# A change to a kernel

A Trainium2 kernel in raw Bass. Each change is traced through the code before it is run; then its result is given, and at the end why.

## The inputs

From the reference program:

~~~python
D_MODEL = 1024
BATCH = 1
SEQ = 512
DEPTH = 1
GRID_W = 64
CTX_LEN = 256
HEAD_DIM = 64
ATT_W = D_MODEL // 2
NA_HEADS = ATT_W // HEAD_DIM
NA_ROWS_MAX = 8
NA_COLS = 16
NA_QCOLS = 16
SG_W = D_MODEL // 4
SG_GROUPS = 4
SG_CHUNK = 128
CV_W = D_MODEL // 4
CV_GROUPS = 4
CV_KERNEL = 31
MIX_W = ATT_W + SG_W + CV_W
N_IN = 3 * ATT_W + 2 * SG_W + 2 * CV_W
D_FF = 256 * ((8 * D_MODEL // 3 + 255) // 256)
FFN_KERNEL = 3
EPS = 1e-6
NEG_INF = -1e30
ATT_HEADS = 8
ATT_WIDTH = ATT_HEADS * HEAD_DIM
CONV_GROUPS = 8
CONV_WIDTH = D_MODEL - ATT_WIDTH
CONV_K = 3
FFN_CONV_K = 3
D_FF_2 = 2816
Q_BLOCK = 128
RMS_EPS = 1e-6
IN_COLS = 3 * ATT_WIDTH + 3 * CONV_WIDTH + 2 * D_MODEL
IN_SPLITS = (ATT_WIDTH, 2 * ATT_WIDTH, 3 * ATT_WIDTH,
             3 * ATT_WIDTH + CONV_WIDTH, 3 * ATT_WIDTH + 2 * CONV_WIDTH,
             3 * ATT_WIDTH + 3 * CONV_WIDTH, 3 * ATT_WIDTH + 3 * CONV_WIDTH + D_MODEL)
_drawn_inputs = setup_inputs
def setup_inputs(seed=0):
    out = dict(first_inputs(seed))
    for name, value in second_inputs(seed + 1).items():
        if name != "x":
            out[name + "_2"] = value
    return out
def setup_inputs(seed=0):
    import zlib
    import numpy as np
    out = dict(_drawn_inputs(seed))
    spreads = {}
    factors = {'norm1_g': 2.992,
     'na_rpb': 4.91,
     'sg_norm_g': 6.116,
     'sg_norm_b': 8.0,
     'sg_b': 3.152,
     'cv_b': 8.0,
     'cv_norm_g': 18.297,
     'cv_norm_b': 40.027,
     'ffn_conv_b': 21.477,
     'norm2_g': 6.006}
    for name, (base, spread) in spreads.items():
        noise = np.random.default_rng([zlib.crc32(name.encode()), seed]).standard_normal(out[name].shape)
        drawn = base * np.exp(spread * noise) if base else spread * noise
        out[name] = __import__('jax').numpy.asarray(drawn.astype(out[name].dtype))
    for name, factor in factors.items():
        out[name] = (out[name] * factor).astype(out[name].dtype)
    return out
~~~

## The kernel

This version passes the check below. Parts that the changes do not touch are left out, as marked.

~~~python
from contextlib import ExitStack
import numpy as np
import concourse.bass as bass
from concourse import mybir
from concourse.alu_op_type import AluOpType as ALU
F32 = mybir.dt.float32
F32R = mybir.dt.float32r
ACT = mybir.ActivationFunctionType
AX = mybir.AxisListType
P = 128
D = 1024
KC = D // P
T = 512
TT = T // P
# ... lines 15 to 18 left out
ATT = HEADS * HD
AC = ATT // P
# ... lines 21 to 27 left out
FC = DFF // P
GRID_W = 64
ROWS = T // GRID_W
WIN = 16
SPAN = 32
GROUP = 8
CBLK = GRID_W // WIN
SPAN_START = [min(max(WIN * b - WIN // 2, 0), GRID_W - SPAN) for b in range(CBLK)]
SPAN_OFFS = sorted({SPAN_START[b] - WIN * b for b in range(CBLK)}, reverse=True)
SCALE = HD ** -0.5
EPS = 1e-6
NEG = -1e30
SLOT = 1024
# ... lines 41 to 53 left out
CONST_SIZES = [
    ("identity", P), ("group_mean", P), ("minus_ones", P), ("minus_tri", P), ("causal_neg", P),
# ... lines 56 to 58 left out
_at = 0
for _name, _n in CONST_SIZES:
    CONSTS[_name] = (_at, _n)
# ... lines 62 to 67 stand in the diff
OUT_ORDER = [0, 1, 4, 5, 6, 7, 2, 3]
OUT_SPLIT = 5
UP_TURN = 4
EARLY_SLOTS = (0, 1, 2, 3, 4, 5, 0, 1, 2, 3, 0, 1)
ADA_TILES = 8
EARLY_ROWS = KC
ROWS_BEFORE_NORM2 = 3 * KC
BETWEEN = [step for c in range(AC) for step in (("conv", c, 0), ("conv", c, 1), ("gate", 2 * c), ("conv", c, 2), ("gate", 2 * c + 1))]
# ... lines 76 to 79 left out
        self.io, self.load, self.tile_load, self.where, self.first, self.n_rows = io, [], [], [], {}, EARLY_ROWS
# ... lines 81 to 90 left out
        at = 0
# ... lines 92 to 114 left out
    l.tile("last", io["w_out_last"][:, :], OUT_SPLIT * P, 0, OUT_SPLIT)
# ... lines 116 to 147 left out
    fill, turn = [], [0]
# ... lines 149 to 178 left out
    total, done, order, at = sum(w for w, _ in fill), 0.0, [step for _, step in first_of_all], 0
# ... lines 180 to 196 left out
    pairs = AC * CBLK
# ... lines 198 to 209 left out
    order, at = [("between", 0)], 1
# ... lines 211 to 222 left out
def two_blocks(nc, io, out):
    with ExitStack() as whole:
        def sb(stack, name, shape, dt=F32):
            return stack.enter_context(nc.sbuf_tensor(name, shape, dt))
        def semaphore(name):
            return whole.enter_context(nc.semaphore(name))
        x = sb(whole, "x_res", [P, KC, T])
        h_hi = sb(whole, "h_hi", [P, KC, T], F32R)
        h_lo = sb(whole, "h_lo", [P, KC, T], F32R)
        cols = sb(whole, "cols_sb", [P, N_COLUMNS])
        consts = sb(whole, "consts_sb", [P, N_CONSTS])
        ones = sb(whole, "ones", [P, 1])
        mod = sb(whole, "mod", [P, 6 * KC])
        gain = sb(whole, "gain", [P, KC])
        squares = sb(whole, "squares", [P, 2, T])
# ... lines 238 to 243 stand in the diff
        raw = sb(whole, "raw_w", [P, RAW, SLOT])
        w_hi = sb(whole, "w_hi", [P, KEPT, SLOT], F32R)
        w_lo = sb(whole, "w_lo", [P, KEPT, SLOT], F32R)
        silu_c = sb(whole, "silu_c", [P, KC, 2])
        banks = whole.enter_context(nc.psum_tensor("banks", [P, 8, T], F32))
        bank = [banks[:, b, :] for b in range(8)]
        score_banks, turned_banks = banks[:, 0:2, :], banks[:, 2:4, :]
        with ExitStack() as modulated:
            silu_row = sb(modulated, "silu_row", [P, D])
# ... lines 253 to 285 left out
        with ExitStack() as branch:
# ... lines 287 to 291 left out
            with ExitStack() as stick:
# ... lines 293 to 297 left out
                with ExitStack() as undivided:
                    sp = sb(undivided, "sp", [P, STICK, T])
                sp_lo = sb(stick, "sp_lo", [P, STICK, T], F32R)
                minus = sb(stick, "minus", [P, 4 * P], F32R)
            with ExitStack() as merge:
# ... lines 303 to 309 stand in the diff
            y2_buf = sb(ffn2, "y2_buf", [P, KC, T])
        def col(name, i=0):
            at = COLUMNS[name][0] + i
            return cols[:, at:at + 1]
# ... lines 314 to 319 left out
        identity = const("identity")
# ... lines 321 to 325 left out
        sums, means, square_sums, stds, sg_factors = (stats[:, n * TT:(n + 1) * TT] for n in range(5))
        probs, probs_t = (squares, normed), (exact, probs_more)
        ada_sums = cv_scratch[:, :, 0:2 * P]
        factor, factor_ctx = cv_acc[:, 0, :], sg_square[:, :]
# ... lines 330 to 335 left out
            return a.rearrange("p (r g c) -> p r g c", r=ROWS, c=GROUP)
        low, high = slice(0, P // 2), slice(P // 2, P)
# ... lines 338 to 343 stand in the diff
            semaphore(f"in_{n}") for n in ("c", "cols", "consts", "crow", "xc", "sg_small", "vmid", "out"))
        s_bias = [semaphore(f"in_bias{i}") for i in range(2)]
        s_early = [semaphore(f"in_early{i}") for i in range(6)]
        s_x = [semaphore(f"in_x{i}") for i in range(KC // 2)]
        s_raw = [semaphore(f"in_raw{i}") for i in range(RAW)]
        s_hi = semaphore("tile_hi")
        s_lo = semaphore("tile_ready")
        s_used = semaphore("tile_used")
        s_cleared, s_modulation, s_ada_sums, s_selected = (semaphore(n) for n in ("cleared", "ada_tile", "ada_sums", "ada_selected"))
        s_row = semaphore("ada_row")
        s_ones, s_pads, s_silu_c, s_silu_row = (semaphore(n) for n in ("ones", "pads", "silu_c", "silu_row"))
        s_own = semaphore("vector_own")
        s_own_act = semaphore("scalar_own")
        class Count:
            def __init__(self, sem, base):
                self.sem, self.base = sem, base
            def at(self, n):
                return self.sem, self.base + n
            def chunk(self, k):
                return self.base + k + 1
        NORM_COUNTS = {"square": KC, "add": KC - 2, "sum": 1, "root": 1, "factor": 1, "spread": 1}
        norm_sems = [[semaphore(f"norm{i}_{n}") for n in NORM_COUNTS] for i in range(2)]
        norm_base = [[0] * len(NORM_COUNTS) for _ in range(2)]
        class NormSems:
            def __init__(self, at, **others):
                self.square, self.add, self.sum, self.root, self.factor, self.spread = (
                    Count(*of) for of in zip(norm_sems[at], norm_base[at]))
                for i, (n, counted) in enumerate(NORM_COUNTS.items()):
                    norm_base[at][i] += others.get(n, counted)
                self.bank, self.at = NORM_BANKS[at], at * TT
# ... lines 374 to 380 stand in the diff
            def __init__(self, plain, exact, both):
                self.plain, self.exact, self.hi, self.lo = (
                    Count(sem, KC * stages) for sem, stages in zip(input_sems, (plain, exact, both, both)))
        h_one, h_two, h_three, h_four = (InputSems(*n) for n in ((0, 0, 0), (0, 1, 1), (2, 1, 3), (4, 1, 5)))
        h_ctx = InputSems(0, 0, 0)
        h_ctx.plain, h_ctx.exact, h_ctx.hi, h_ctx.lo = (Count(semaphore(f"context_{n}"), 0) for n in ("plain", "exact", "hi", "lo"))
        s_factor, s_factor_ctx, s_xn, s_mods, s_gains, s_mod = (
            semaphore(n) for n in ("factor", "factor_ctx", "x_normed", "mods", "gains", "mod"))
        s_cv_gate, s_cv_in, s_tap_v = (semaphore(n) for n in ("cv_gate", "cv_in", "tap_v"))
        s_gelu_v, s_gelu_u, s_sg_turned, s_sg_copied, s_sg_centred, s_sg_root, s_sg_ready, s_sg_mixed, s_sg_done = (
            semaphore(n) for n in ("gelu_v", "gelu_u", "sg_turned", "sg_copied", "sg_centred", "sg_root", "sg_ready",
                                   "sg_mixed", "sg_done"))
        s_k_sum, s_k, s_v_sum, s_v, s_q = (semaphore(n) for n in ("k_sum", "k", "v_sum", "v", "q"))
        s_scores, s_max, s_exp, s_recip, s_probs, s_over, s_copied, s_values = (
            semaphore(n) for n in ("scores", "max", "exp", "recip", "probs", "over", "copied", "values"))
        s_gmean, s_gsquare, s_gcentred, s_groot, s_gfactor, s_gspread, s_gnorm, s_cv_out = (
            semaphore(n) for n in ("g_mean", "g_square", "g_centred", "g_root", "g_factor", "g_spread", "g_norm", "cv_out"))
        s_att, s_mix_hi, s_mix_lo, s_x1, s_late = (semaphore(n) for n in ("att", "mix_hi", "mix_lo", "x1", "late_out"))
# ... lines 399 to 404 stand in the diff
        s_cc, s_ccx, s_cc_centre, s_ccb, s_cnv_hi, s_cnv_lo, s_att_hi, s_att_lo = (
# ... lines 406 to 425 stand in the diff
        def stick_columns(n, j, t=None):
            b, at = stick_place(n, j)
            return b, slice(at + ((j if t is None else t) - j) * P, at + (TT - j) * P)
        VALUES_BANK, BETWEEN_BANKS = STICK, NORM_BANKS
        HALF = T // 2
        HALVES = [slice(0, HALF), slice(HALF, T)]
        NT = TT // 2
        FINAL_ORDER = (OUT_SPLIT, *range(OUT_SPLIT))
        ADA_BANKS = (4, 5, 4, NORM_BANKS[0])
        LATE_BANKS = (1, 2, 3, 4, 5)
        LAST_TWO = (OUT_SPLIT + 1, OUT_SPLIT + 2)
        TAP_PRODUCTS = 124
        PAIRS = [(c, b) for c in range(AC) for b in range(CBLK)]
        def last_two_bank(n, half):
            return 2 * half + n
# ... lines 441 to 446 stand in the diff
        def tensor_program(e):
            freed = {}
            def free(b):
                if b in freed:
                    e.wait_ge(*freed[b])
            def product(dst, lhs_hi, lhs_lo, rhs_hi, rhs_lo, first, last):
                e.matmul(dst, lhs_hi, rhs_lo, start=first, stop=False)
                e.matmul(dst, lhs_lo, rhs_hi, start=False, stop=False)
# ... lines 455 to 461 stand in the diff
                    hi, lo = tile_of(t + i)
                    for j in range(count):
                        k, w = k0 + j, slice(j * P, (j + 1) * P)
                        if i == 0 and j == 0:
                            free(b)
                        if ready is not None:
                            e.wait_ge(ready, need(k) if need else k + 1)
                        done = product(bank[b][:, :], hi[:, w], lo[:, w], src_hi[:, k, :], src_lo[:, k, :],
# ... lines 470 to 476 left out
            def side_by_side(t, banks, src_hi, src_lo, ready, need=None):
                parts = [tile_of(t + i) for i in range(2)]
                k0, count, _ = loads.where[t]
                for b in banks:
                    free(b)
                for j in range(count):
                    k, w = k0 + j, slice(j * P, (j + 1) * P)
                    e.wait_ge(ready, need(k) if need else k + 1)
                    for (hi, lo), b in zip(parts, banks):
                        done = product(bank[b][:, :], hi[:, w], lo[:, w], src_hi[:, k, :], src_lo[:, k, :], j == 0, j == count - 1)
                        if j == count - 1:
                            done.then_inc(s_used, 1)
            def half_steps(t, b, half, src_hi, src_lo, at=0, order=range(KC), ready=None, need=None, done=None):
                hi, lo = tile_of(t)
                tok = HALVES[half]
                for j, k in enumerate(order):
                    w = slice(j * P, (j + 1) * P)
                    if j == 0 and at == 0:
                        free(b)
                    if ready is not None:
                        e.wait_ge(ready, need(half, k))
                    last = product(bank[b][:, at:at + HALF], hi[:, w], lo[:, w], src_hi[:, k, tok], src_lo[:, k, tok], j == 0, j == KC - 1)
                    if j == KC - 1 and done is not None:
                        last.then_inc(done, 1)
                    yield
            def half_linear(*of, **more):
                for _ in half_steps(*of, **more):
                    pass
            def side_by_side_halves(half, tiles, banks, ready, need, done, between):
                steps = [half_steps(t, b, half, h_hi, h_lo, at=HALF * half, ready=ready, need=need, done=done) for t, b in zip(tiles, banks)]
                for k in range(KC):
                    for block_steps in steps:
                        next(block_steps)
                    if k in between:
                        between[k](1)
                for block_steps in steps:
                    for _ in block_steps:
                        pass
            def sum_over_partitions(b, part, nt, first, last):
                for t in range(nt):
                    done = e.matmul(bank[b][:, t:t + 1], part[:, t * P:(t + 1) * P], ones[:, :], start=(first and t == 0),
                                    stop=(last and t == nt - 1), skip_group_check=True)
                return done
            def norm_sum(n, total, last_part, nt):
                free(n.bank)
                e.wait_ge(s_ones, 1)
                e.wait_ge(*n.add.at(KC - 2))
                sum_over_partitions(n.bank, total, nt, True, False)
                e.wait_ge(*n.square.at(KC))
                sum_over_partitions(n.bank, last_part, nt, False, True).then_inc(n.sum.sem, 1)
# ... lines 527 to 530 left out
            def norm_spread(n, nt):
                e.wait_ge(*n.factor.at(1))
                e.wait_ge(s_consts, 16)
                spread(n.bank, rstd[:, n.at:n.at + nt], nt).then_inc(n.spread.sem, 1)
# ... lines 535 to 779 left out
                hi, lo = tile_of(W["last"])
# ... lines 781 to 942 left out
            def stick_values(c):
# ... lines 944 to 946 left out
                for j in range(TT):
                    for n, part in enumerate((low, high)):
                        h = 2 * c + n
                        b, columns = stick_columns(n, j)
# ... lines 951 to 955 left out
            for kind, *of in STEPS:
# ... lines 957 to 960 left out
                elif kind == "sums":
# ... lines 962 to 964 left out
            for o in range(KC):
                t = W["merge"] + 3 * o
                b = [(turn + 3 * o + n) % 6 for n in range(3)]
                linear(t, 1, b[0], h_hi, h_lo)
                linear(t + 1, 1, b[1], att_hi, att_lo, s_att_lo if o == 0 else None)
                linear(t + 2, 1, b[2], cnv_hi, cnv_lo, s_cnv_lo if o == 0 else None)
# ... lines 971 to 1002 stand in the diff
            for o in range(KC - 1):
                b = (turn + o) % 6
                linear(W["down2"] + 3 * o, 3, b, a2_hi, a2_lo, s_a2_lo.sem if o == 0 else None, s_a2_lo.chunk)
                freed[b] = s_y2.at(o + 1)
# ... lines 1007 to 1010 left out
            def last_product(half, i):
                t = W["down2"] + 3 * o + i
                k0, count, _ = loads.where[t]
                hi, lo = tile_of(t)
                b, tok = product_banks[half], HALVES[half]
# ... lines 1016 to 1045 left out
        def scalar_program(e):
            kept = 0
            def prepare(upto):
                nonlocal kept
# ... lines 1050 to 1058 stand in the diff
                    e.wait_ge(*n.add.at(k - ring))
                e.activation(part if k else total, src, ACT.Square, scale=scale).then_inc(n.square.sem, 1)
            def root(n, nt, count=1):
                e.wait_ge(*n.sum.at(count))
                e.wait_ge(s_cols, 16)
                e.activation(std[:, n.at:n.at + nt], bank[n.bank][:, 0:nt], ACT.Sqrt, scale=1.0 / D, bias=col("eps")).then_inc(n.root.sem, 1)
            def split_hi(src, dst, done):
                e.activation(dst, src, ACT.Copy).then_inc(done, 1)
            def modulated(k):
# ... lines 1068 to 1071 left out
                e.activation(grid_of(h_hi[:, k, :]), rows_of(x_normed(k)), ACT.Identity, scale=gains[:, k, 0:1],
                             bias=mods[:, k, 0:1]).then_inc(h_one.hi.sem, 1)
                e.activation(exact[:, k % 2, :], x_normed(k), ACT.Identity, scale=gains[:, k, 0:1],
                             bias=mods[:, k, 0:1]).then_inc(h_one.exact.sem, 1)
# ... lines 1076 to 1265 left out
                             bias=col("eps")).then_inc(n_two.root.sem, 1)
# ... lines 1267 to 1423 left out
            for o in range(KC):
                t, u, y = W["merge"] + 3 * o, gates[:, o, :], exact[:, o % 2, :]
                prepare(t + 5)
# ... lines 1427 to 1432 left out
                prepare(t + 6)
                e.wait_ge(s_m_sum, o + 1)
# ... lines 1435 to 1460 stand in the diff
                    e.wait_ge(s_used, W["up2"] + 2 * f + n + 1)
                    if f >= 2:
# ... lines 1463 to 1469 stand in the diff
                split_hi(u, a2_hi[:, f, :], s_a2_hi.sem)
            turn = (turn + 2 * FC) % 6
            e.preload_act_table(ACT.Sqrt)
            for o in range(KC - 1):
                prepare(W["down2"] + 3 * o + 5)
# ... lines 1475 to 1478 left out
                e.activation(squares[:, (o - 1) % 2, :] if o else exact[:, 0, :], b, ACT.Square).then_inc(s_last_sq, 1)
                e.activation(y2_buf[:, o, :], b, ACT.Copy).then_inc(s_y2.sem, 1)
            prepare(N_TILES)
            turn = (turn + KC - 1) % 6
            for half in range(2):
# ... lines 1484 to 1488 left out
                b = bank[(turn + half) % 6][:, 0:HALF]
                e.activation(squares[:, half, 0:HALF], b, ACT.Square).then_inc(s_last_sq, 1)
                e.activation(y2_buf[:, KC - 1, HALVES[half]], b, ACT.Copy).then_inc(s_y2_half, 1)
                e.wait_ge(s_last_sum, half + 1)
                e.activation(std[:, NT * half:NT * half + NT], bank[NORM_BANKS[half]][:, 0:NT], ACT.Sqrt, scale=1.0 / D,
                             bias=col("eps")).then_inc(s_last_root, 1)
        def vector_program(e):
            kept = own = taps = rows_done = 0
# ... lines 1497 to 1505 stand in the diff
                nonlocal own
                own += 1
                instruction.then_inc(s_own, 1)
            def then():
                e.wait_ge(s_own, own)
            def add(n, k, total, part):
                e.wait_ge(*n.square.at(k + 1))
                if k > 1:
                    e.wait_ge(*n.add.at(k - 1))
                e.tensor_tensor(total, total, part, ALU.add).then_inc(n.add.sem, 1)
            def reciprocal_root(n, nt):
                e.wait_ge(*n.root.at(1))
                e.reciprocal(rstd[:, n.at:n.at + nt], std[:, n.at:n.at + nt]).then_inc(n.factor.sem, 1)
# ... lines 1519 to 1923 left out
            e.wait_ge(*n_final.square.at(KC + 1))
            e.wait_ge(*n_final.add.at(KC - 2))
# ... lines 1926 to 1931 stand in the diff
                e.scalar_tensor_tensor(out=x[:, k, :], in0=x[:, k, :], scalar=col("final_norm_g", k), in1=bank[n_final.bank][:, :],
                                       op0=ALU.mult, op1=ALU.mult).then_inc(s_x1n, 1)
# ... lines 1934 to 1938 left out
            def stick_scores(c):
                for n, part in enumerate(STICK_PARTS):
# ... lines 1941 to 1943 left out
            def stick_split(c, n):
                part = STICK_PARTS[n]
# ... lines 1946 to 1980 left out
            for o in range(KC):
# ... lines 1982 to 1985 left out
                e.tensor_tensor(u, bank[(turn + 3 * o + 1) % 6][:, :], u, ALU.mult).then_inc(s_ga, 1)
                e.wait_ge(s_gate_c, o + 1)
                e.wait_ge(s_used, t + 3)
                e.tensor_tensor(y, bank[(turn + 3 * o + 2) % 6][:, :], y, ALU.mult).then_inc(s_gc, 1)
                low(t + 6)
                e.wait_ge(s_ga, o + 1)
                e.wait_ge(s_gc, o + 1)
                e.tensor_tensor(u, u, y, ALU.add).then_inc(s_m_sum, 1)
# ... lines 1994 to 2028 stand in the diff
                    src, w = bank[(turn + 2 * f + n) % 6][:, :], 3 * (n * FC + f)
                    e.wait_ge(*s_up2_centre.at(2 * f + n + 1))
# ... lines 2031 to 2041 stand in the diff
                if k > 1:
                    e.wait_ge(s_last_add, k - 1)
                e.tensor_tensor(exact[:, 0, :], exact[:, 0, :], squares[:, (k - 1) % 2, :], ALU.add).then_inc(s_last_add, 1)
# ... lines 2045 to 2051 left out
            for half in range(2):
                tok, at = HALVES[half], NT * half
# ... lines 2054 to 2059 left out
                for k in range(KC):
# ... lines 2061 to 2063 left out
                    if k not in POOL_CHUNKS:
                        e.wait_ge(*s_yn2.at(KC * half + k + 1))
                        e.tensor_tensor(x[:, k, tok], x[:, k, tok], y, ALU.add).then_inc(s_x3_v.sem, 1)
        def gpsimd_program(e):
            def bias(c):
                e.dma_start(biased[:, c % 2, :, :, :, :, :], io["bias"][c, :, :, :, :, :, :]).then_inc(s_bias[c % 2], 16)
            e.wait_ge(*h_ctx.lo.at(KC))
            bias(0)
            bias(1)
            e.wait_ge(s_row, EARLY_ROWS)
            e.wait_ge(s_v, TT)
            e.dma_start(v_mid[low, :, :], v_loc[high, 0:CBLK - 1, :]).then_inc(s_vmid, 16)
            e.dma_start(v_mid[high, :, :], v_loc[low, 1:CBLK, :]).then_inc(s_vmid, 16)
            e.dma_start(sg_small[:, :], io["sg_small"]).then_inc(s_sg_small, 16)
# ... lines 2078 to 2094 stand in the diff
                    e.wait_ge(*s_yn2.at(KC * half + k + 1))
                    e.tensor_tensor(x[:, k, tok], x[:, k, tok], y2_buf[:, k, tok], ALU.add).then_inc(s_x3_p.sem, 1)
        def sync_program(e):
            def load(first, beyond):
                for i in range(first, beyond):
                    if i >= RAW:
                        kind, _, _, n = loads.load[i - RAW]
# ... lines 2102 to 2105 left out
                    _, src, n, _ = loads.load[i]
# ... lines 2107 to 2181 left out
    for part in range(4):
# ... lines 2183 to 2202 left out
    small = {
        "ada_b": columns(i["ada_b"][0]),
        "ada_b4": np.repeat(columns(i["ada_b"][0])[:, :2 * KC].reshape(P, 2, KC).transpose(0, 2, 1), 2, axis=2).reshape(P, -1),
        "norm1_g2": np.repeat(columns(i["norm1_g"][0]), 2, axis=1), "norm2_g": columns(i["norm2_g"][0]),
        "final_norm_g": columns(i["final_norm_g"]), "cv_w": tap_columns(i["cv_w"][0]), "cv_b": columns(i["cv_b"][0]),
        "cv_norm_g": columns(i["cv_norm_g"][0]), "cv_norm_b": columns(i["cv_norm_b"][0]),
# ... lines 2209 to 2257 left out
~~~

## The check

Each version is built for the chip and then run in the instruction-level simulator with its race detector on. The run must end, and the outputs must be finite and agree with the reference within bounds. A version can fail by a data race, a semaphore race, a deadlock, NaN or inf, wrong values, a read of memory that it has not written, or a refusal by the build. The simulator fills memory that was never written with NaN and refuses most reads of bytes that still belong to an earlier tile.

## Change 1, to the kernel above

~~~diff
--- before.py
+++ after.py
@@ -62,6 +62,8 @@
     _at += _n
 N_CONSTS = _at
 KEPT = 3
+LATE_KEPT = 5
+OUT_UNITS = 11
 STICK = 5
 RAW = 3
 NORM_BANKS = (6, 7)
@@ -238,6 +240,7 @@
         normed = sb(whole, "normed", [P, 2, T])
         exact = sb(whole, "exact", [P, 2, T])
         small = sb(whole, "small", [P, TT])
+        x_total = sb(whole, "x_total", [P, TT])
         both_gains = sb(whole, "both_gains", [P, KC])
         std = sb(whole, "std", [P, 2 * TT])
         rstd = sb(whole, "rstd", [P, 2 * TT])
@@ -303,7 +306,11 @@
                 m_hi = sb(merge, "m_hi", [P, KC, T], F32R)
                 m_lo = sb(merge, "m_lo", [P, KC, T], F32R)
                 y_buf = sb(merge, "y_buf", [P, KC, T])
-                pairs = sb(merge, "square_pairs", [P, 4, T])
+                products = sb(merge, "products", [P, 4, T])
+        with ExitStack() as between_stages:
+            sb(between_stages, "late_place", [P, 2, T])
+            late_hi = sb(between_stages, "late_hi", [P, LATE_KEPT, SLOT], F32R)
+            late_lo = sb(between_stages, "late_lo", [P, LATE_KEPT, SLOT], F32R)
         with ExitStack() as ffn2:
             a2_hi = sb(ffn2, "a2_hi", [P, FC, T], F32R)
             a2_lo = sb(ffn2, "a2_lo", [P, FC, T], F32R)
@@ -338,6 +345,15 @@
         loads = load_order(io)
         W = loads.first
         N_TILES = len(loads.tile_load)
+        def kept_at(t):
+            n, ring = t - W["out2"], KC + 3
+            if n < 3:
+                return (w_hi[:, t % KEPT, :], w_lo[:, t % KEPT, :]), t - KEPT
+            if n < KC or ring <= n < ring + 3:
+                at = n - 3 if n < KC else n - ring
+                return (late_hi[:, at, :], late_lo[:, at, :]), W["out2"] - 1 if n < KC else t - KC
+            at = (W["out2"] + (n - KC if n < ring else n - ring - 3)) % KEPT
+            return (w_hi[:, at, :], w_lo[:, at, :]), t - KC if n < ring else t - 6 if n < ring + 6 else t - KEPT
         row_load = [i for i, entry in enumerate(loads.load) if entry[0] == "row"]
         MIXER, STEPS = mixer_order(W), stick_order()
         s_c, s_cols, s_consts, s_crow, s_xc, s_sg_small, s_vmid, s_out = (
@@ -374,7 +390,8 @@
         n_one, n_ctx, n_two = NormSems(0, add=KC - 1), NormSems(0), NormSems(0, square=KC + 2, add=KC + 1, sum=2, root=2, factor=2, spread=2)
         n_final = NormSems(1, square=KC + 1, add=KC - 1)
         n_three = NormSems(0, square=KC + 1, add=KC, sum=2, root=2, factor=2, spread=2)
-        n_post, n_four = NormSems(1), NormSems(0)
+        n_post = NormSems(1, square=OUT_UNITS, add=OUT_UNITS - 3, sum=4, root=2, factor=2, spread=2)
+        n_four = NormSems(0, square=OUT_UNITS, add=OUT_UNITS - 3, sum=0, root=2, factor=2, spread=2)
         n_final.bank = NORM_BANKS[0]
         input_sems = [semaphore(f"input_{n}") for n in ("plain", "exact", "hi", "lo")]
         class InputSems:
@@ -399,6 +416,7 @@
         s_up_centre, s_up_conv, s_up_silu, s_up_act, s_a_hi, s_a_lo = (
             semaphore(n) for n in ("up_centre", "up_conv", "up_silu", "up_act", "a_hi", "a_lo"))
         s_x1f, s_x1n, s_down_half = semaphore("x1_ffn"), semaphore("x1_normed"), Count(s_late, OUT_SPLIT + 1)
+        s_out2_half = Count(s_late, OUT_SPLIT + 2)
         s_minus, s_qk2, s_v2_sum, s_v2 = (semaphore(n) for n in ("minus", "qk2", "v2_sum", "v2"))
         s_zsum, s_third, s_zabs, s_zexp, s_zln, s_spf, s_sp, s_zall, s_zexpw, s_zval, s_gate_raw = (
             semaphore(f"stick_{n}") for n in ("scores", "third", "abs", "exp", "ln", "softplus", "sp", "sums", "weights", "values", "gate"))
@@ -406,20 +424,15 @@
             semaphore(n) for n in ("cc", "ccx", "cc_centre", "ccb", "cnv_hi", "cnv_lo", "att_hi", "att_lo"))
         s_gate_a, s_gate_c, s_ga, s_gc, s_m_sum, s_m_hi, s_m_lo = (
             semaphore(n) for n in ("gate_a", "gate_c", "gated_a", "gated_c", "merged", "m_hi", "m_lo"))
-        s_y, s_yn, s_x2_v, s_x2_p, s_pair = (semaphore(n) for n in ("y", "y_normed", "x2_v", "x2_p", "pair"))
+        s_y, s_yn, s_x2_v, s_x2_p = (semaphore(n) for n in ("y", "y_normed", "x2_v", "x2_p"))
+        s_x1_total, s_cross, s_cross_add, s_x2_total = (semaphore(n) for n in ("x1_total", "cross", "cross_add", "x2_total"))
         s_up2_centre, s_up2_conv, s_up2_gelu, s_up2_act, s_a2_hi, s_a2_lo = (
             Count(sem, FC) for sem in (s_up_centre, s_up_conv, s_up_silu, s_up_act, s_a_hi, s_a_lo))
         s_y2_half, s_last, s_last_sq, s_last_add, s_last_sum, s_last_root, s_last_f, s_last_spread = (
             semaphore(n) for n in ("y2_half", "last", "last_square", "last_add", "last_sum", "last_root", "last_factor",
                                    "last_spread"))
-        s_y2, s_yn2, s_x3_v, s_x3_p = Count(s_y, KC), Count(s_yn, KC), Count(s_x2_v, KC - 2), Count(s_x2_p, 2)
+        s_y2, s_yn2, s_x3_v, s_x3_p = Count(s_y, OUT_UNITS), Count(s_yn, 2 * KC), Count(s_x2_v, 2 * KC), Count(s_x2_p, 0)
         POOL_CHUNKS = (1, 4)
-        def by_engine(k, vector, pool):
-            if k in POOL_CHUNKS:
-                return pool, POOL_CHUNKS.index(k) + 1
-            return vector, k + 1 - sum(c < k for c in POOL_CHUNKS)
-        def x2_by(k):
-            return by_engine(k, s_x2_v, s_x2_p)
         STICK_PARTS = (slice(0, 2), slice(2, STICK))
         def stick_place(n, j):
             return {0: (n, 0), 1: (2 + n, 0), 2: (4, n * 2 * P), 3: (2 + n, 3 * P)}[j]
@@ -441,6 +454,12 @@
         def piece(half, k):
             i = KC * half + k
             return normed[:, i // 2 % 2, HALVES[i % 2]]
+        OUTPUT_UNITS = [(o, slice(0, T)) for o in range(KC - 3)] + [(o, HALVES[half]) for half in range(2) for o in range(KC - 3, KC)]
+        Y_SQUARES, CROSS, SCALED_SQUARES = range(3)
+        totals = [exact[:, 0, :], products[:, 0, :], products[:, 1, :]]
+        parts_of = [exact[:, 1, :], products[:, 2, :], products[:, 3, :]]
+        def added_before(u):
+            return sum(1 for v in range(1, u) if OUTPUT_UNITS[v][0] < KC - 1)
         def early_at(i):
             slot = EARLY_SLOTS[i]
             return early[:, slot, :, :], (s_early[slot], 16 * EARLY_SLOTS[:i + 1].count(slot))
@@ -455,7 +474,7 @@
                 return e.matmul(dst, lhs_hi, rhs_hi, start=False, stop=last)
             def tile_of(t):
                 e.wait_ge(s_lo, t + 1)
-                return w_hi[:, t % KEPT, :], w_lo[:, t % KEPT, :]
+                return kept_at(t)[0]
             def linear_steps(t, n_tiles, b, src_hi, src_lo, ready=None, need=None):
                 for i in range(n_tiles):
                     k0, count, _ = loads.where[t + i]
@@ -971,32 +990,71 @@
                 freed[b[0]], freed[b[1]], freed[b[2]] = (s_gate_c, o + 1), (s_ga, o + 1), (s_gc, o + 1)
             turn = (turn + 3 * KC) % 6
             side_by_side(W["out2"], (turn, (turn + 1) % 6), m_hi, m_lo, s_m_lo)
-            for o in range(KC):
+            for o in range(KC - 3):
                 b = (turn + o) % 6
                 if o >= 2:
                     linear(W["out2"] + o, 1, b, m_hi, m_lo)
-                freed[b] = (s_y, o + 1)
+                freed[b] = n_four.square.at(o + 1)
+            SUMS_BANKS = (NORM_BANKS[1], (turn + KC - 1) % 6)
+            def output_sum(half, what):
+                for part in (totals[what], parts_of[what]):
+                    for n in range(NT):
+                        at = what * NT + n
+                        done = e.matmul(bank[SUMS_BANKS[half]][:, at:at + 1], part[:, (NT * half + n) * P:(NT * half + n + 1) * P], ones[:, :],
+                                        start=(at == 0 and part is totals[what]), stop=True, skip_group_check=True)
+                return done
+            def output_sums(half):
+                last = OUT_UNITS - 3 * (1 - half)
+                free(SUMS_BANKS[half])
+                e.wait_ge(*n_post.add.at(added_before(last)))
+                e.wait_ge(*n_post.square.at(last))
+                output_sum(half, Y_SQUARES).then_inc(n_post.sum.sem, 1)
+                e.wait_ge(s_cross_add, added_before(last))
+                e.wait_ge(s_cross, last)
+                output_sum(half, CROSS)
+                e.wait_ge(*n_four.add.at(added_before(last)))
+                e.wait_ge(*n_four.square.at(last))
+                output_sum(half, SCALED_SQUARES).then_inc(n_post.sum.sem, 1)
+                freed[SUMS_BANKS[half]] = (s_x2_total, half + 1)
+            def post_spread(half):
+                free(NORM_BANKS[half])
+                e.wait_ge(*n_post.factor.at(half + 1))
+                at = n_post.at + NT * half
+                for n in range(NT):
+                    done = e.matmul(bank[NORM_BANKS[half]][:, n * P:(n + 1) * P], rstd[:, at + n:at + n + 1].to_broadcast([P, P]), identity,
+                                    start=True, stop=True)
+                done.then_inc(n_post.spread.sem, 1)
+            def fourth_spread(half):
+                e.wait_ge(*n_four.factor.at(half + 1))
+                at = n_four.at + NT * half
+                for n in range(NT):
+                    done = e.matmul(bank[NORM_BANKS[half]][:, HALF + n * P:HALF + (n + 1) * P], rstd[:, at + n:at + n + 1].to_broadcast([P, P]),
+                                    identity, start=True, stop=True)
+                done.then_inc(n_four.spread.sem, 1)
+            for o in range(KC - 3, KC):
+                half_linear(W["out2"] + o, (turn + o) % 6, 0, m_hi, m_lo, done=s_late)
+            for o in range(KC - 3, KC):
+                b = (turn + o) % 6
+                for j, _ in enumerate(half_steps(W["out2"] + o, b, 1, m_hi, m_lo, at=HALF, done=s_used)):
+                    if (o, j) == (KC - 3, 4):
+                        output_sums(0)
+                    elif (o, j) == (KC - 2, 0):
+                        post_spread(0)
+                    elif (o, j) == (KC - 2, 6):
+                        fourth_spread(0)
+                freed[b] = n_four.square.at(OUT_UNITS - KC + 1 + o)
             turn = (turn + KC) % 6
-            norm_sum(n_post, exact[:, 0, :], squares[:, 0, :], TT)
-            norm_spread(n_post, TT)
-            freed[n_post.bank] = (s_yn, KC)
-            free(n_four.bank)
-            for k in range(KC):
-                if k >= KC - 2:
-                    e.wait_ge(*n_four.square.at(k + 1))
-                    done = sum_over_partitions(n_four.bank, pairs[:, k % 4, :], TT, False, k == KC - 1)
-                elif k % 2:
-                    e.wait_ge(s_pair, k // 2 + 1)
-                    done = sum_over_partitions(n_four.bank, pairs[:, k % 4 - 1, :], TT, k == 1, False)
-                else:
-                    continue
-                done.then_inc(n_four.sum.sem, 1)
-            norm_spread(n_four, TT)
-            freed[n_four.bank] = h_four.plain.at(KC)
-            side_by_side(W["up2"], (turn, (turn + 1) % 6), h_hi, h_lo, h_four.lo.sem, h_four.lo.chunk)
+            def fourth_ready(half, k):
+                return h_four.lo.chunk(KC * half + k)
+            places = [(turn + n) % 6 for n in range(LATE_KEPT)]
+            tiles = [W["up2"] + n for n in range(LATE_KEPT)]
+            side_by_side_halves(0, tiles, places, h_four.lo.sem, fourth_ready, None, {1: output_sums, 4: post_spread, 6: fourth_spread})
+            side_by_side_halves(1, tiles, places, h_four.lo.sem, fourth_ready, s_used, {})
+            for half in range(2):
+                freed[NORM_BANKS[half]] = h_four.plain.at(KC * (half + 1))
             for o in range(2 * FC):
                 b = (turn + o) % 6
-                if o >= 2:
+                if o >= LATE_KEPT:
                     linear(W["up2"] + o, 1, b, h_hi, h_lo)
                 freed[b] = s_up2_conv.at(o + 1)
             turn = (turn + 2 * FC) % 6
@@ -1050,9 +1108,10 @@
                 for t in range(kept, min(upto, N_TILES)):
                     i, n = loads.tile_load[t], loads.where[t][2]
                     e.wait_ge(s_raw[i % RAW], 16 * (i // RAW + 1))
-                    if t >= KEPT:
-                        e.wait_ge(s_used, t - KEPT + 1)
-                    e.activation(w_hi[:, t % KEPT, 0:n], raw[:, i % RAW, 0:n], ACT.Copy).then_inc(s_hi, 1)
+                    (hi, _), last = kept_at(t)
+                    if last >= 0:
+                        e.wait_ge(s_used, last + 1)
+                    e.activation(hi[:, 0:n], raw[:, i % RAW, 0:n], ACT.Copy).then_inc(s_hi, 1)
                 kept = max(kept, upto)
             def square(n, k, src, total, part, ring=2, scale=1.0):
                 if k > ring:
@@ -1435,26 +1494,64 @@
                 split_hi(u, m_hi[:, o, :], s_m_hi)
             turn = (turn + 3 * KC) % 6
             e.preload_act_table(ACT.Sqrt)
-            for o in range(KC):
-                prepare(min(W["out2"] + o + 3, W["up2"] + 1))
+            def output_unit(u):
+                o, tok = OUTPUT_UNITS[u]
+                src = bank[(turn + o) % 6][:, tok]
+                if added_before(u):
+                    e.wait_ge(*n_post.add.at(added_before(u)))
+                e.activation((parts_of if u else totals)[Y_SQUARES][:, tok], src, ACT.Square).then_inc(n_post.square.sem, 1)
+                e.activation(y_buf[:, o, tok], src, ACT.Copy, scale=col("norm_mix_post_2", o)).then_inc(s_y, 1)
+                if added_before(u):
+                    e.wait_ge(*n_four.add.at(added_before(u)))
+                e.activation((parts_of if u else totals)[SCALED_SQUARES][:, tok], src, ACT.Square,
+                             scale=col("norm_mix_post_2", o)).then_inc(n_four.square.sem, 1)
+            def post_root(half):
+                at = n_post.at + NT * half
+                e.wait_ge(*n_post.sum.at(2 * half + 1))
+                e.activation(std[:, at:at + NT], bank[(NORM_BANKS[1], (turn + KC - 1) % 6)[half]][:, 0:NT], ACT.Sqrt, scale=1.0 / D,
+                             bias=col("eps")).then_inc(n_post.root.sem, 1)
+            def fourth_root(half):
+                at = n_four.at + NT * half
+                e.wait_ge(s_x2_total, half + 1)
+                e.activation(std[:, at:at + NT], small[:, NT * half:NT * half + NT], ACT.Sqrt).then_inc(n_four.root.sem, 1)
+            def fourth_hi(half, k):
+                e.wait_ge(*h_four.plain.at(KC * half + k + 1))
+                split_hi(piece(half, k), h_hi[:, k, HALVES[half]], h_four.hi.sem)
+            e.wait_ge(s_m_lo, KC)
+            prepare(W["out2"] + 5)
+            for o in range(KC - 3):
+                prepare(W["out2"] + (7, 8, 10, 11, 12)[o])
                 e.wait_ge(s_used, W["out2"] + o + 1)
-                b = (turn + o) % 6
-                square(n_post, o, bank[b][:, :], exact[:, 0, :], squares[:, (o - 1) % 2, :])
-                e.activation(y_buf[:, o, :], bank[b][:, :], ACT.Copy).then_inc(s_y, 1)
+                output_unit(o)
+            prepare(W["up2"] + LATE_KEPT)
+            for o in range(KC - 3, KC):
+                e.wait_ge(*s_out2_half.at(o - KC + 4))
+                output_unit(o)
+            post_root(0)
+            e.wait_ge(s_used, W["out2"] + KC - 2)
+            output_unit(KC)
+            fourth_root(0)
+            prepare(W["up2"] + LATE_KEPT + 1)
+            fourth_hi(0, 0)
+            e.wait_ge(s_used, W["out2"] + KC - 1)
+            output_unit(KC + 1)
+            fourth_hi(0, 1)
+            fourth_hi(0, 2)
+            e.wait_ge(s_used, W["out2"] + KC)
+            output_unit(KC + 2)
+            fourth_hi(0, 3)
+            post_root(1)
+            fourth_hi(0, 4)
+            fourth_hi(0, 5)
+            fourth_root(1)
+            fourth_hi(0, 6)
+            fourth_hi(0, 7)
+            for k in range(KC):
+                fourth_hi(1, k)
+            e.preload_act_table(ACT.Gelu_apprx_tanh)
             turn = (turn + KC) % 6
-            prepare(W["up2"] + 2)
-            root(n_post, TT)
-            for k in range(KC):
-                e.wait_ge(*x2_by(k))
-                if k >= 4:
-                    e.wait_ge(*n_four.sum.at((k - 4) // 2 + 1))
-                e.activation(pairs[:, k % 4, :], x[:, k, :], ACT.Square).then_inc(n_four.square.sem, 1)
-            root(n_four, TT, KC // 2 + 1)
-            for k in range(KC):
-                e.wait_ge(*h_four.plain.at(k + 1))
-                split_hi(exact[:, k % 2, :], h_hi[:, k, :], h_four.hi.sem)
             for f in range(FC):
-                prepare(W["up2"] + 2 * f + (4 if f else 3))
+                prepare(W["up2"] + ((7, 9)[f] if f < 2 else 2 * f + 4))
                 u, y = normed[:, f % 2, :], exact[:, f % 2, :]
                 b = [(turn + 2 * f + n) % 6 for n in range(2)]
                 for n, (dst, w) in enumerate(((u, 3 * f + 2), (y, 3 * (FC + f) + 2))):
@@ -1463,7 +1560,7 @@
                         e.wait_ge(*s_a2_lo.at(f - 1))
                     e.activation(dst, bank[b[n]][:, :], ACT.Copy, scale=col("conv_ffn_w_2", w)).then_inc(s_up2_centre.sem, 1)
                     if n == 0:
-                        prepare(W["up2"] + 2 * f + 4)
+                        prepare(W["up2"] + max(2 * f + 4, 8))
                 e.wait_ge(*s_up2_conv.at(2 * f + 2))
                 e.activation(y, y, ACT.Gelu_apprx_tanh).then_inc(s_up2_gelu.sem, 1)
                 e.wait_ge(*s_up2_act.at(f + 1))
@@ -1497,9 +1594,9 @@
             def low(upto):
                 nonlocal kept
                 for t in range(kept, min(upto, N_TILES)):
-                    i, n, s = loads.tile_load[t], loads.where[t][2], t % KEPT
+                    i, n, (hi, lo) = loads.tile_load[t], loads.where[t][2], kept_at(t)[0]
                     e.wait_ge(s_hi, t + 1)
-                    e.tensor_tensor(w_lo[:, s, 0:n], raw[:, i % RAW, 0:n], w_hi[:, s, 0:n].bitcast(F32),
+                    e.tensor_tensor(lo[:, 0:n], raw[:, i % RAW, 0:n], hi[:, 0:n].bitcast(F32),
                                     ALU.subtract).then_inc(s_lo, 1)
                 kept = max(kept, upto)
             def step(instruction):
@@ -1926,6 +2023,10 @@
             e.tensor_tensor(exact[:, 0, :], exact[:, 0, :], squares[:, 0, :], ALU.add).then_inc(n_final.add.sem, 1)
             low(W["qk2"] + 5)
             reciprocal_root(n_final, TT)
+            e.wait_ge(*n_final.factor.at(1))
+            step(e.tensor_tensor(x_total[:, :], rstd[:, n_final.at:n_final.at + TT], std[:, n_three.at:n_three.at + TT], ALU.mult))
+            then()
+            e.tensor_tensor(x_total[:, :], x_total[:, :], x_total[:, :], ALU.mult).then_inc(s_x1_total, 1)
             low(W["qk2"] + 6)
             e.wait_ge(*n_final.spread.at(1))
             for k in range(KC):
@@ -1994,35 +2095,112 @@
                 e.wait_ge(s_m_hi, o + 1)
                 e.tensor_tensor(m_lo[:, o, :], u, m_hi[:, o, :].bitcast(F32), ALU.subtract).then_inc(s_m_lo, 1)
             turn = (turn + 3 * KC) % 6
-            for o in range(KC):
-                low(min(W["out2"] + o + 3, W["up2"] + 1))
-                if o >= 2:
-                    add(n_post, o - 1, exact[:, 0, :], squares[:, (o - 2) % 2, :])
+            def cross(u):
+                o, tok = OUTPUT_UNITS[u]
+                if added_before(u):
+                    e.wait_ge(s_cross_add, added_before(u))
+                e.wait_ge(s_y, u + 1)
+                e.tensor_tensor((parts_of if u else totals)[CROSS][:, tok], x[:, o, tok], y_buf[:, o, tok], ALU.mult).then_inc(s_cross, 1)
+            def output_add(u, what, part_sem, add_sem):
+                tok = OUTPUT_UNITS[u][1]
+                e.wait_ge(*part_sem)
+                if added_before(u):
+                    e.wait_ge(*add_sem.at(added_before(u)))
+                e.tensor_tensor(totals[what][:, tok], totals[what][:, tok], parts_of[what][:, tok], ALU.add).then_inc(add_sem.sem, 1)
+            def output_unit(u):
+                cross(u)
+                if u:
+                    output_add(u, Y_SQUARES, n_post.square.at(u + 1), n_post.add)
+                    output_add(u, CROSS, (s_cross, u + 1), Count(s_cross_add, 0))
+                    output_add(u, SCALED_SQUARES, n_four.square.at(u + 1), n_four.add)
+            def post_factor(half):
+                at = n_post.at + NT * half
+                e.wait_ge(*n_post.root.at(half + 1))
+                e.reciprocal(rstd[:, at:at + NT], std[:, at:at + NT]).then_inc(n_post.factor.sem, 1)
+            def fourth_total(half):
+                tokens = slice(NT * half, NT * half + NT)
+                f, v = rstd[:, n_post.at + NT * half:n_post.at + NT * half + NT], small[:, tokens]
+                sums = bank[(NORM_BANKS[1], (turn + KC - 1) % 6)[half]]
+                e.wait_ge(*n_post.sum.at(2 * half + 2))
+                e.wait_ge(*n_post.factor.at(half + 1))
+                step(e.tensor_tensor(v, sums[:, SCALED_SQUARES * NT:SCALED_SQUARES * NT + NT], f, ALU.mult))
+                then()
+                step(e.scalar_tensor_tensor(out=v, in0=sums[:, CROSS * NT:CROSS * NT + NT], scalar=2.0, in1=v, op0=ALU.mult, op1=ALU.add))
+                then()
+                step(e.tensor_tensor(v, v, f, ALU.mult))
+                then()
+                e.wait_ge(s_x1_total, 1)
+                step(e.scalar_tensor_tensor(out=v, in0=v, scalar=1.0 / D, in1=x_total[:, tokens], op0=ALU.mult, op1=ALU.add))
+                then()
+                e.tensor_scalar(v, v, EPS, None, ALU.max).then_inc(s_x2_total, 1)
+            def fourth_factor(half):
+                at = n_four.at + NT * half
+                e.wait_ge(*n_four.root.at(half + 1))
+                e.reciprocal(rstd[:, at:at + NT], std[:, at:at + NT]).then_inc(n_four.factor.sem, 1)
+            def added_y(half, k):
+                i, tok = KC * half + k, HALVES[half]
+                if k == 0:
+                    e.wait_ge(*n_post.spread.at(half + 1))
+                    e.wait_ge(s_y, OUT_UNITS - 3 * (1 - half))
+                    e.wait_ge(s_cross, OUT_UNITS - 3 * (1 - half))
+                e.tensor_tensor(y_buf[:, k, tok], y_buf[:, k, tok], bank[NORM_BANKS[half]][:, 0:HALF], ALU.mult).then_inc(s_yn, 1)
+                e.wait_ge(s_yn, i + 1)
+                e.tensor_tensor(x[:, k, tok], x[:, k, tok], y_buf[:, k, tok], ALU.add).then_inc(s_x2_v, 1)
+            def fourth_plain(half, k):
+                i = KC * half + k
+                if k == 0:
+                    e.wait_ge(*n_four.spread.at(half + 1))
+                if i >= 4:
+                    e.wait_ge(*h_four.lo.at(i - 3))
+                e.wait_ge(s_x2_v, i + 1)
+                e.scalar_tensor_tensor(out=piece(half, k), in0=x[:, k, HALVES[half]], scalar=col("norm_ffn_pre_2", k),
+                                       in1=bank[NORM_BANKS[half]][:, HALF:T], op0=ALU.mult, op1=ALU.mult).then_inc(h_four.plain.sem, 1)
+            def fourth_lo(half, k):
+                e.wait_ge(*h_four.hi.at(KC * half + k + 1))
+                e.tensor_tensor(h_lo[:, k, HALVES[half]], piece(half, k), h_hi[:, k, HALVES[half]].bitcast(F32),
+                                ALU.subtract).then_inc(h_four.lo.sem, 1)
+            low(W["out2"] + 5)
+            for o in range(KC - 3):
+                low(W["out2"] + (7, 8, 10, 11, 12)[o])
+                output_unit(o)
+            low(W["up2"] + LATE_KEPT)
+            output_unit(KC - 3)
+            output_unit(KC - 2)
+            cross(KC - 1)
+            post_factor(0)
+            fourth_total(0)
+            added_y(0, 0)
+            added_y(0, 1)
+            fourth_factor(0)
+            output_unit(KC)
+            fourth_plain(0, 0)
+            low(W["up2"] + LATE_KEPT + 1)
+            for k in range(KC - 1):
+                if k + 2 < KC:
+                    added_y(0, k + 2)
+                fourth_plain(0, k + 1)
+                fourth_lo(0, k)
+                if k == 0:
+                    output_unit(KC + 1)
+                elif k == 2:
+                    cross(KC + 2)
+                elif k == 3:
+                    post_factor(1)
+                    fourth_total(1)
+                elif k == 5:
+                    fourth_factor(1)
+            added_y(1, 0)
+            added_y(1, 1)
+            fourth_lo(0, KC - 1)
+            fourth_plain(1, 0)
+            for k in range(KC):
+                if k + 2 < KC:
+                    added_y(1, k + 2)
+                if k + 1 < KC:
+                    fourth_plain(1, k + 1)
+                fourth_lo(1, k)
             turn = (turn + KC) % 6
-            low(W["up2"] + 2)
-            reciprocal_root(n_post, TT)
-            e.wait_ge(*n_post.spread.at(1))
-            e.wait_ge(s_y, KC)
-            for k in range(KC):
-                e.scalar_tensor_tensor(out=y_buf[:, k, :], in0=y_buf[:, k, :], scalar=col("norm_mix_post_2", k),
-                                       in1=bank[n_post.bank][:, :], op0=ALU.mult, op1=ALU.mult).then_inc(s_yn, 1)
-                if k not in POOL_CHUNKS:
-                    e.wait_ge(s_yn, k + 1)
-                    e.tensor_tensor(x[:, k, :], x[:, k, :], y_buf[:, k, :], ALU.add).then_inc(s_x2_v, 1)
-            reciprocal_root(n_four, TT)
-            def fourth_lo(k):
-                e.wait_ge(*h_four.hi.at(k + 1))
-                e.tensor_tensor(h_lo[:, k, :], exact[:, k % 2, :], h_hi[:, k, :].bitcast(F32), ALU.subtract).then_inc(h_four.lo.sem, 1)
-            e.wait_ge(*n_four.spread.at(1))
-            for k in range(KC):
-                if k >= 2:
-                    e.wait_ge(*h_four.lo.at(k - 1))
-                e.scalar_tensor_tensor(out=exact[:, k % 2, :], in0=x[:, k, :], scalar=col("norm_ffn_pre_2", k),
-                                       in1=bank[n_four.bank][:, :], op0=ALU.mult, op1=ALU.mult).then_inc(h_four.plain.sem, 1)
-                if k >= 1:
-                    fourth_lo(k - 1)
-            fourth_lo(KC - 1)
-            low(W["up2"] + 3)
+            low(W["up2"] + 7)
             for f in range(FC):
                 u, y = normed[:, f % 2, :], exact[:, f % 2, :]
                 for n, dst in enumerate((u, y)):
@@ -2031,11 +2209,13 @@
                     step(before(src, dst, col("conv_ffn_w_2", w), 2))
                     then()
                     before(src, dst, col("conv_ffn_w_2", w + 1), 1).then_inc(s_up2_conv.sem, 1)
+                    if n == 0:
+                        low(W["up2"] + 8)
                 e.wait_ge(*s_up2_gelu.at(f + 1))
                 e.tensor_tensor(u, u, y, ALU.mult).then_inc(s_up2_act.sem, 1)
                 e.wait_ge(*s_a2_hi.at(f + 1))
                 e.tensor_tensor(a2_lo[:, f, :], u, a2_hi[:, f, :].bitcast(F32), ALU.subtract).then_inc(s_a2_lo.sem, 1)
-                low(W["up2"] + 2 * f + 6)
+                low(W["up2"] + (2 * f + 6 if f else 9))
             turn = (turn + 2 * FC) % 6
             def last_add(k):
                 e.wait_ge(s_last_sq, k + 1)
@@ -2078,17 +2258,6 @@
             for c in range(2, AC):
                 e.wait_ge(s_max, CBLK * (c - 1))
                 bias(c)
-            def add_chunk(k):
-                e.wait_ge(s_yn, k + 1)
-                e.tensor_tensor(x[:, k, :], x[:, k, :], y_buf[:, k, :], ALU.add).then_inc(s_x2_p, 1)
-            def pair(k):
-                e.wait_ge(*n_four.square.at(k + 1))
-                e.tensor_tensor(pairs[:, k % 4 - 1, :], pairs[:, k % 4 - 1, :], pairs[:, k % 4, :], ALU.add).then_inc(s_pair, 1)
-            add_chunk(1)
-            pair(1)
-            pair(3)
-            add_chunk(4)
-            pair(5)
             for half in range(2):
                 for k in POOL_CHUNKS:
                     tok = HALVES[half]
~~~

### Trace

1. Hunks in order.
 - Constants `LATE_KEPT = 5`, `OUT_UNITS = 11`.
 - `x_total` [P,4]. `pairs` becomes `products` (same size). `late_hi`/`late_lo` (20 KiB each) sit behind a 4 KiB `late_place`.
 - `kept_at` replaces `t % KEPT` in the tensor, scalar and vector programs.
 - New norm counts for `n_post`/`n_four`; `s_out2_half`; four new semaphores; new bases for `s_y2`, `s_yn2`, `s_x3_v`, `s_x3_p`.
 - `OUTPUT_UNITS`, `totals`, `parts_of`, `added_before`.
 - Tensor: out2 in 5 whole and 3 halved tiles, `output_sums`, two spreads per half, and up2 opening with five halved tiles.
 - Scalar and vector: matching units, roots, factors and splits. Vector also fills `x_total`. Gpsimd loses its adds and pairs.

2. Does `kept_at` overwrite a live weight slot? With n = t - out2, n = 3..7 use late slots 0..4 after `W["out2"] - 1`. n = 8,9,10 take the w slots of n = 0,1,2 with last t-8. n = 11,12,13 take late 0,1,2 with last t-8, that is n = 3,4,5. n = 14,15,16 reuse the slots of n = 8,9,10 with last t-6, and n = 17 reuses n = 14 with last t-3. `s_used` rises in tile order: the first halves of out2+5..7 increment `s_late`, and only their second halves increment `s_used`. Every slot has its exact previous user, so this closes.

3. Do the late tiles overlay live bytes? `e.wait_ge(s_m_lo, KC)` precedes the first late write, so the merge inputs are finished. The late region ends 44 KiB after its base. The buffers ahead of `m_hi` are in lines left out, so that overlap cannot be summed. Against `a2_hi`, late slot 0 covers chunks 2 and 3. Its tile up2+3 is used before chunk 2, whose scalar work waits for `s_used` of up2+5 and up2+6. Slots 1 and 2 cover chunks 4..7 and also finish in time.

4. Does the raw ring deadlock? Scalar at o=0 prepares out2+5 and out2+6; raw for out2+6 needs low(out2+3), which vector does before its loop in `low(W["out2"] + 5)`. At o=2 scalar prepares out2+8 and out2+9; raw for +9 needs low(+6), done at vector o=0. At o=4 tile +11 needs `s_used` of out2+3 and low(+8), done at vector o=2. Tile +12 then needs out2+4 used and low(+9). No cycle appears.

5. Unit counts. Units are 0..4 whole, 5,6,7 on half 0 and 8,9,10 on half 1. Adds happen for 1..6, 8 and 9, that is 8, matching `OUT_UNITS - 3`. `added_before(8)` is 6 and `added_before(11)` is 8. `output_sums(0)` waits for 6 adds and 8 squares, `output_sums(1)` for 8 and 11. `s_y` rises 11, `s_yn` 16, `s_x2_v` 16, `s_x2_p` 0, matching the new bases. The base 7 of `s_out2_half` depends on earlier `s_late` increments that are left out.

6. Are the statistics right? Vector forms (S·f + 2C)·f/D + x_total, which is the mean square of x + f·g·y plus eps when x_total is the mean square of x plus eps. Whether `std` of `n_three` is taken before the final scaling is in lines left out. The `max` with EPS keeps the root positive. `cross` reads x before `added_y` changes it: `added_y(0,0)` follows `cross(7)`, and `added_y(1,0)` follows `cross(10)` and waits for `s_cross` 11. Each dependent `small` step has `then()`.

7. SBUF reuse. Unit 8 writes columns HALF.. of the parts while the tensor engine reads columns 0..HALF, so these are disjoint. `normed` pieces number four, and `fourth_plain` waits for lo `i - 3` from i = 4. Both close.

8. Which banks do the halved out2 tiles use? With base turn, tile 5 half 0 goes to bank turn+5, columns 0:HALF, by `half_linear(..., done=s_late)`. Scalar unit 5 waits for `s_out2_half.at(1)` and reads that bank three times. After tiles 6 and 7, the tensor engine issues `half_steps(W["out2"] + o, b, 1, m_hi, m_lo, at=HALF, done=s_used)` into bank turn+5, columns HALF:T. Is there a wait for scalar? `free(b)` runs only when `j == 0 and at == 0`, so it is skipped. `ready` is None. The tile wait concerns weights already split. The first wait on squares is in `output_sums(0)`, after step j=4. Five products can therefore run against scalar's read of the same bank and partitions. The Trainium skill, on PSUM, says that two engines in one bank and quadrant collide even at disjoint columns, and that the guard must be by bank. Nothing orders this pair; in time, tiles 6 and 7 may hide it.

9. Do the sums share that weakness? `output_sum(half, Y_SQUARES).then_inc(n_post.sum.sem, 1)` releases scalar's `post_root(0)`, which reads bank 7, columns 0:2. The tensor engine goes on to `output_sum(half, CROSS)` in bank 7, columns 2:4, after waiting only for `s_cross_add` 6 and `s_cross` 8. Vector reached both in `cross(KC - 1)` before `post_factor(0)`, so neither depends on the root. The scaled sums wait for `n_four` adds and squares, also complete before the root. The matmuls can follow immediately, just as scalar starts reading. Half 1 repeats this in bank turn+1.

10. Do the spreads share it too? For half 0, vector's next bank 6 read after `fourth_factor(0)` is `fourth_plain(0,0)`, which waits for the spread, so that closes. For half 1, `fourth_factor(1)` at k == 5 releases `fourth_spread(1)` into bank 7, columns HALF:T. Vector then issues `added_y(1, 0)` and `added_y(1, 1)`, reading bank 7, columns 0:HALF, before `fourth_plain(1, 0)` waits for `n_four.spread`. The wait in `added_y` covers only the post spread, finished earlier. This is a third unordered pair.

11. Other banks: up2's five places are turn+2..turn+6 mod 6, which avoid the sums bank turn+1. The sixth tile takes turn+1 after `s_x2_total` 2. These close.

12. Slots, counts and SBUF columns hold in the printed lines. The fault is PSUM sharing by column rather than by bank, at three places. The out2 tail pair comes first in program order; the square-sum root against the cross sums is the one most likely to overlap in time. No wait closes any of them. The forecast is a PSUM bank race, with some doubt over how strictly the check treats disjoint columns.

Verdict before the run: it fails with a data race (chance of passing: 42 in 100).

### Result

The version failed with a data race.

~~~text
PsumBankConflict: PSUM bank conflict (core 0): PE WRITE(banks) and the earlier Activation READ(banks) both use PSUM bank 2, partitions 0-31, and nothing orders them: the earlier instruction is Activation instruction #592 and engine PE is only synchronized with Activation instructions through #575.
Prior Instruction I-9387 : ACT Activation wait:S[norm0_add]>=34 out=[dt.float32@products_set+1536:[[2048, 128], [1, 256]]] in=[dt.float32@banks_set+1024:[[4096, 128], [1, 256]], 0, dt.float32@cols_sb_set+281:[[447, 128], [1, 1]], 0] func=ActivationFunctionType.Square  update:S[norm0_square]++1
Current Instruction I-5802 :  PE Matmult wait:S[tile_ready]>=159 out=[dt.float32@banks_set+1280:[[4096, 128], [1, 256]]] in=[dt.float32r@m_lo_set+256:[[4096, 128], [1, 256]], dt.float32r@late_hi_set+2048:[[5120, 128], [1, 128]]] start_tensor_calc=True stop_tensor_calc=False tile_size=(128, 128) tile_position=(0, 0) 
~~~

## Trying a fix

Step 8 found it: ACT #592 is unit 5's scaled square, reading columns 0 to 255 of bank 2, and I-5802 opens `out2+5`'s second half at 1280, columns 256 onward. PE needs that square's count. Steps 9 and 10 name two like slips; both need bank-wide ordering.

~~~diff
--- before.py
+++ after.py
@@ -1027,4 +1027,5 @@
             def fourth_spread(half):
                 e.wait_ge(*n_four.factor.at(half + 1))
+                e.wait_ge(s_yn, KC * half + 2)
                 at = n_four.at + NT * half
                 for n in range(NT):
@@ -1036,4 +1037,5 @@
             for o in range(KC - 3, KC):
                 b = (turn + o) % 6
+                e.wait_ge(*n_four.square.at(o + 1))
                 for j, _ in enumerate(half_steps(W["out2"] + o, b, 1, m_hi, m_lo, at=HALF, done=s_used)):
                     if (o, j) == (KC - 3, 4):
@@ -1508,5 +1510,5 @@
             def post_root(half):
                 at = n_post.at + NT * half
-                e.wait_ge(*n_post.sum.at(2 * half + 1))
+                e.wait_ge(*n_post.sum.at(2 * half + 2))
                 e.activation(std[:, at:at + NT], bank[(NORM_BANKS[1], (turn + KC - 1) % 6)[half]][:, 0:NT], ACT.Sqrt, scale=1.0 / D,
                              bias=col("eps")).then_inc(n_post.root.sem, 1)
~~~

Each second half now follows the last scalar read of its bank, each root follows all three sums, and `fourth_spread(1)` follows `added_y(1, 1)`. The new counts, 6 to 8 squares, sums 2 and 4, and `s_yn` 2 and 10, are all reached without the waiting instruction, so no deadlock should arise. No total changes. The main risk is a hidden fault in the late-slot overlay, the `x_total` formula or a left-out line; a pass is likely. Chance of passing: 80 in 100.

The patched version passed the check.

The pass confirms the patch as a whole, in the simulator; it was not run on a chip, and no run tested its three hunks alone. It cures the fault and keeps the halves, giving up `post_root`'s overlap with the later sums. Two parts add no order: for tiles out2+6 and out2+7 `output_sums(0)` already waits for 8 squares, and `s_yn` 2 already precedes `fourth_factor(0)`.

## Why change 1 failed

The rule, in the message and the Trainium skill's PSUM page, goes by bank and quadrant, not columns: two engines' accesses to one bank and quadrant must be ordered, here the tensor engine's write after the scalar engine's read.

Before the change the tensor engine wrote each out2 tile whole, in one go, so the scalar engine read a bank only when its tile was complete, and `freed[b]` guarded the next write. In a norm bank the root waited for the last of the sums, and the readers of a spread waited for the whole spread.

On a chip an overlap in time raises `PSUM_COLLISION` and corrupts the read even at disjoint columns; whether these two overlap was not run.

The trace in hindsight. Step 8 decided it, naming the exact pair of accesses. The result settles step 12's doubt about disjoint columns: the check refuses them.

Step 3 is false in "waits for `s_used` of up2+5 and up2+6": for f = 2 the counts W["up2"]+5 and +6 mean tiles up2+4 and up2+5. Its conclusion about chunk 2 still holds. Step 9 is loose in "reached both in `cross(KC - 1)`": that call raises `s_cross` to 8, while `s_cross_add` reaches 6 in `output_unit(KC - 2)` just before it. Both still precede `post_factor(0)`, so its conclusion holds.

Steps 9 and 10 name further unordered pairs that the failing run did not reach. The patched version orders both, so no run shows the check refusing either. Step 12's "most likely to overlap in time" was a guess. Steps 3, 5 and 6 left points to omitted lines; the patched version passed with those parts unchanged.

To carry over. When a PSUM tile is split into column halves so that a reader starts on the first, check that the writer of the second waits for that reader; a free check skipped for a nonzero column offset leaves the bank unguarded unless another wait orders the two.
